# A change to a kernel

A Trainium2 kernel in raw Bass. Each change is traced through the code before it is run; then its result is given, and at the end why.

## The inputs

From the reference program:

~~~python
D_MODEL = 1024
BATCH = 1
SEQ = 256
DEPTH = 2
D_MIX = D_MODEL
DIFF_WIDTH = D_MIX // 2
DSA_WIDTH = D_MIX - DIFF_WIDTH
DIFF_HEADS = 4
DIFF_V_DIM = DIFF_WIDTH // DIFF_HEADS
DIFF_QK_DIM = DIFF_V_DIM // 2
DSA_HEADS = 4
DSA_HEAD_DIM = DSA_WIDTH // DSA_HEADS
IDX_HEADS = 8
IDX_DIM = 64
INDEX_TOPK = 256
ROPE_THETA = 500000.0
ROPE_FRACTION = 4
Q_BLOCK = 128
NORM_EPS = 1e-6
SUBLN_EPS = 1e-5
LN_EPS = 1e-6
SPLIT_SIZES = (
    DIFF_WIDTH, DIFF_WIDTH, DIFF_WIDTH, DIFF_WIDTH,
    DSA_WIDTH, DSA_WIDTH, DSA_WIDTH, DSA_WIDTH,
    IDX_HEADS * IDX_DIM, IDX_DIM, IDX_HEADS,
)
N_IN = sum(SPLIT_SIZES)
SPLIT_OFFSETS = [int(o) for o in np.cumsum(SPLIT_SIZES)[:-1]]
kernel_name = 'hybrid_diffattn_dsa_parallel_heads'
_drawn_inputs = setup_inputs
def setup_inputs(seed: int = 0) -> dict:
    key = jax.random.key(seed)
    ks = jax.random.split(key, 14)
    nrm = jax.random.normal
    f32 = jnp.float32
    return {
        'x': nrm(ks[0], (BATCH, SEQ, D_MODEL), f32),
        'positions': jnp.arange(SEQ, dtype=jnp.int32),
        'pre_norm_w': 1.0 + 0.02 * nrm(ks[1], (DEPTH, D_MODEL), f32),
        'post_norm_w': 1.0 + 0.02 * nrm(ks[2], (DEPTH, D_MODEL), f32),
        'w_in': nrm(ks[3], (DEPTH, D_MODEL, N_IN), f32) * D_MODEL ** -0.5,
        'w_out': nrm(ks[4], (DEPTH, D_MIX, D_MODEL), f32) * D_MIX ** -0.5,
        'lambda_q1': 0.1 * nrm(ks[5], (DEPTH, DIFF_QK_DIM), f32),
        'lambda_k1': 0.1 * nrm(ks[6], (DEPTH, DIFF_QK_DIM), f32),
        'lambda_q2': 0.1 * nrm(ks[7], (DEPTH, DIFF_QK_DIM), f32),
        'lambda_k2': 0.1 * nrm(ks[8], (DEPTH, DIFF_QK_DIM), f32),
        'diff_subln_w': 1.0 + 0.02 * nrm(ks[9], (DEPTH, DIFF_V_DIM), f32),
        'idx_k_norm_w': 1.0 + 0.02 * nrm(ks[10], (DEPTH, IDX_DIM), f32),
        'idx_k_norm_b': 0.02 * nrm(ks[11], (DEPTH, IDX_DIM), f32),
    }
def setup_inputs(seed=0):
    import zlib
    import numpy as np
    out = dict(_drawn_inputs(seed))
    spreads = {}
    factors = {}
    for name, (base, spread) in spreads.items():
        noise = np.random.default_rng([zlib.crc32(name.encode()), seed]).standard_normal(out[name].shape)
        drawn = base * np.exp(spread * noise) if base else spread * noise
        out[name] = __import__('jax').numpy.asarray(drawn.astype(out[name].dtype))
    for name, factor in factors.items():
        out[name] = (out[name] * factor).astype(out[name].dtype)
    return out
~~~

## The kernel

This version passes the check below. Parts that the changes do not touch are left out, as marked.

~~~python
from contextlib import ExitStack
import numpy as np
import concourse.bass as bass
from concourse import mybir
F32 = mybir.dt.float32
F32R = mybir.dt.float32r
I32 = mybir.dt.int32
ALU = mybir.AluOpType
ACT = mybir.ActivationFunctionType
AX = mybir.AxisListType
P = 128
DEPTH = 2
SEQ = 256
D_MODEL = 1024
WIDTH = 512
HEADS = 4
E = WIDTH // HEADS
DIFF_QK = E // 2
IDX_HEADS = 8
IDX_DIM = WIDTH // IDX_HEADS
N_IN = 9 * WIDTH + IDX_DIM + IDX_HEADS
TOPK = min(256, SEQ // 4)
ROPE_THETA = 500000.0
ROPE_FRACTION = 4
NORM_EPS, SUBLN_EPS, LN_EPS = 1e-6, 1e-5, 1e-6
BLOCKS = SEQ // P
KT = D_MODEL // P
FIRST_TILES = 2
SINGLE = 4
SPLIT = WIDTH // 2
CUTS = (slice(0, WIDTH), slice(WIDTH, D_MODEL))
LAST_CUTS = (slice(0, WIDTH), slice(WIDTH, WIDTH + SPLIT), slice(WIDTH + SPLIT, D_MODEL))
WARM_UP = 7
HALF = KT // 2
FREQ_AT = DEPTH * KT + DEPTH + BLOCKS
NEG = -1e30
TAKEN = -3e38
TAKEN_ABOVE = -2e38
IQ, MIXED, DG, SG, DQ, DK, SQ, SK, DV, SV = range(10)
PARTS = (8, 9, 3, 7, 0, 1, 4, 5, 2, 6)
TAIL_N = IDX_DIM + IDX_HEADS
CUT = (TAIL_N + WIDTH) // 2
WIDTHS = [CUT if c in (MIXED, DG) else WIDTH for c in range(10)]
CHUNKS = len(WIDTHS)
assert sum(WIDTHS) == N_IN
IN_UNITS = 2 * CHUNKS
UNITS = IN_UNITS + 4
GROUPS = BLOCKS * CHUNKS
RING = 4
assert UNITS % RING == 0
REST = [(c, b) for c in range(2, CHUNKS) for b in range(BLOCKS)]
def order(layer):
    return ([(0, 0), (0, 1), (1, 0), (1, 1)] if layer == 0 else [(0, 0), (1, 0), (0, 1), (1, 1)]) + REST
def place(layer, chunk, b):
    return order(layer).index((chunk, b))
HD = DIFF_QK // ROPE_FRACTION // 2
HS = E // ROPE_FRACTION // 2
NF = HD + HS
PRE_N = FREQ_AT + NF
XT_N = PRE_N + KT * SEQ
ROW = dict(lq1=DIFF_QK, lk1=DIFF_QK, lq2=DIFF_QK, lk2=DIFF_QK, ik_w=IDX_DIM, ik_b=IDX_DIM,
           post=D_MODEL, lam_init=1, one_minus=1)
AT = {}
for _name, _n in ROW.items():
    AT[_name] = (sum(ROW[x] for x in AT), sum(ROW[x] for x in AT) + _n)
ROW_N = sum(ROW.values())
T_IK, T_DK, T_PD0, T_PD1A, T_SK, T_PD1B = 4, 5, 7, 8, 9, 11
T_MD0, T_MD1, T_MS0, T_MS1 = 12, 13, 14, 15
T_USES = 16
PS0, PS1 = range(3, 5)
LANES = 32
SQUARES = P // LANES
S_IDX, S_DIFF0, S_DIFF1, S_DSA0, S_DSA1 = 0, 6, 8, 12, 13
S_USES = 15
SCORES_IN_O = (2, 3, 8, 9)
SCORES_IN_S = tuple(j for j in range(S_USES) if j not in SCORES_IN_O)
class Count:
    def __init__(self, sem, per_layer, before=0):
        self.sem, self.per_layer, self.before = sem, per_layer, before
    def at(self, layer, n):
        return layer * self.per_layer + (self.before + n)
def build_trunk(nc, x, x_t, rows, w_in, w_out, scratch, out):
    ctx = ExitStack()
    with ctx:
        def sb(name, shape, dt=F32):
            return ctx.enter_context(nc.sbuf_tensor(name, shape, dt))
        def pb(name, shape, dt=F32):
            return ctx.enter_context(nc.psum_tensor(name, shape, dt))
        def sem(name):
            return ctx.enter_context(nc.semaphore(name))
        def count(name, per_layer, before=0):
            return Count(sem(name), per_layer, before)
# ... lines 93 to 96 left out
        h_lo = sb("h_lo", [P, KT, SEQ], F32R)
        m_hi = sb("m_hi", [P, HALF, SEQ], F32R)
        m_lo = sb("m_lo", [P, HALF, SEQ], F32R)
        xres = sb("xres", [P, BLOCKS, D_MODEL])
        gate = sb("gate", [P, BLOCKS, 2, WIDTH])
# ... lines 102 to 107 left out
        ikT = sb("ikT", [P, SEQ])
        dqT = sb("dqT", [P, BLOCKS, HEADS, P])
        dkT = sb("dkT", [P, HEADS, SEQ])
        sqT = sb("sqT", [P, BLOCKS, HEADS, P])
        skT = iqT[:, :, :, :].rearrange("p b f t -> p (b f t)").rearrange("p (f s) -> p f s", f=HEADS)
        xt = sb("xt_pbuf", [P, XT_N])
        pbuf = xt[:, PRE_N:XT_N].rearrange("p (a n) -> p a n", n=WIDTH)
        pT = sb("pT", [P, 3, WIDTH])
        mixn = sb("mixn", [P, 2, WIDTH])
        work = [sb("work0", [P, P]), sb("work1", [P, SEQ])]
        top8 = sb("top8", [P, 8])
# ... lines 119 to 126 left out
        neg_half = st[:, 0:8]
        ms_x, rx, ry = st[:, 8:10], st[:, 10:12], st[:, 14:16]
        ms_o, ro = st[:, 16:24], st[:, 24:32]
        ep = st[:, 32:48]
        lam_s, lam_e, neg_lam = st[:, 48:50], st[:, 50:52], st[:, 52:53]
        ik_st, ik_mv, ik_r, ik_e = st[:, 56:68], st[:, 68:72], st[:, 72:74], st[:, 74:76]
        spare = st[:, 76:77]
        iw = st[:, 80:96]
        neg_max = st[:, 96:112]
        sums = st[:, 112:128]
        inv = st[:, 128:144]
        sum_sq = st[:, 144:152]
        subln = st[:, 152:153]
        rd, rs = st[:, 154:156], st[:, 156:158]
        squares = mixn[:, :, :].rearrange("p b n -> p (b n)")
        prob_buf = {PS0: dkT[:, 0:2, :].rearrange("p f t -> p (f t)"), PS1: dqT[:, :, :, :].rearrange("p b f t -> p (b f t)")}
        A = [pb("bank_a0", [P, WIDTH]), pb("bank_a1", [P, WIDTH])]
        S = [pb("bank_s0", [P, WIDTH]), pb("bank_s1", [P, WIDTH])]
        T = [pb("bank_t0", [P, WIDTH]), pb("bank_t1", [P, WIDTH])]
        O = [pb("bank_o0", [P, WIDTH]), pb("bank_o1", [P, WIDTH])]
        def score_bank(j):
            return O[j % 2] if j in SCORES_IN_O else S[j % 2]
        Y = [A, S]
        raw_landed = [count(f"raw_landed{i}", 16 * (UNITS // RING)) for i in range(RING)]
        hi_done = count("hi_done", UNITS)
        lo_done = count("lo_done", UNITS)
        corner_landed = [sem(f"corner_landed{c}") for c in range(2)]
        corner_hi = [sem(f"corner_hi{c}") for c in range(2)]
        corner_lo = sem("corner_lo")
        tile_landed = {k: sem(f"tile_landed{k}") for k in range(1, SINGLE - 1)}
        tile_hi, tile_lo = sem("tile_hi"), sem("tile_lo")
# ... lines 158 to 171 left out
        out_landed = sem("out_landed")
        t_filled = count("t_filled", T_USES, -T_IK)
        t_drained = count("t_drained", T_USES, -T_IK)
        s_filled = count("s_filled", S_USES)
        s_freed = count("s_freed", S_USES)
# ... lines 177 to 185 left out
        ro_ready = count("ro_ready", 2)
        ik_var = count("ik_var", 1)
        ik_rstd = count("ik_rstd", 1)
        ik_ready = count("ik_ready", 1)
        h_hi_done = count("h_hi_done", 4, -4)
        h_lo_done = count("h_lo_done", 4, -4)
        rope_done = count("rope_done", 5)
        iq_filled, iq_copied = sem("iq_filled"), sem("iq_copied")
        iq_squares, iq_landed = sem("iq_squares"), sem("iq_landed")
        dq_squares, sq_squares = count("dq_squares", 1), count("sq_squares", 1)
        iq_put = sem("iq_put")
        dq_put, sq_put = count("dq_put", 16 * SQUARES), count("sq_put", 16 * SQUARES)
        dq_landed, sq_landed = count("dq_landed", 16), count("sq_landed", 16)
        rq_ready = count("rq_ready", BLOCKS)
        prob_squares = count("prob_squares", 2)
        prob_put = {n: count(f"prob_put{n}", 16 * SQUARES) for n in range(PS0, PS1 + 1)}
        prob_landed = {n: count(f"prob_landed{n}", 16) for n in range(PS0, PS1 + 1)}
        subln_ready = count("subln_ready", 1)
        combined = count("combined", 3)
        mixn_ready = count("mixn_ready", 4, 2)
        lam_summed = count("lam_summed", 1)
        lam_exped = count("lam_exped", 1)
        y_split = sem("y_split")
        ident_ready = sem("ident_ready")
        neg_half_ready = sem("neg_half_ready")
        causal_ready = sem("causal_ready")
        angles_ready = sem("angles_ready")
        trig_ready = sem("trig_ready")
        pool_chain = count("pool_chain", POOL_STEPS)
        dve_chain = count("dve_chain", DVE_STEPS)
        pool_setup = sem("pool_setup")
        ends = (S[1], T[0])
        last_ms = st[:, 153:154]
        def chunk_width(u):
            return WIDTHS[u // 2] if u < IN_UNITS else WIDTH
        def unit(ring, u):
            return ring[:, u % RING, :, 0:chunk_width(u)]
        def weights(layer, u):
            if u < IN_UNITS:
                width = WIDTHS[u // 2]
                k0, c0, w = u % 2 * HALF * P, sum(WIDTHS[:u // 2]), w_in
            else:
                width = WIDTH
                k0, c0, w = (u - IN_UNITS) // 2 * HALF * P, (u - IN_UNITS) % 2 * WIDTH, w_out
            return w[layer, k0:k0 + HALF * P, c0:c0 + width].rearrange("(k p) n -> p k n", p=P)
        def param(name):
            a, b = AT[name]
            return prm[:, a:b]
        def bank_of(layer, g):
            if layer == 0 and g in (2, 3):
                return S[g - 2]
            if layer == 0 and g in (4, 5):
                return O[g - 4]
            return A[g % 2]
# ... lines 240 to 242 left out
        def x_at(k):
            return PRE_N + k * SEQ
        def tile(ring, k):
            return ring[:, 0, k:k + 1, :]
        def corner(ring, c):
            return ring[:, 0, 0, c * SPLIT:(c + 1) * SPLIT]
        def piece(ring, u, i):
            return ring[:, u, FIRST_TILES * i:FIRST_TILES * (i + 1), :]
        y_w = pbuf[:, :, :].rearrange("p (b a) n -> p b (a n)", b=BLOCKS)
        ik_tmp = pbuf[:, 1, 0:2 * BLOCKS * 2 * HD].rearrange("p (t b d) -> p t b d", t=2, b=BLOCKS)
        block = ctx.enter_context(nc.Block())
        @block.sync
        def _(sp):
            cuts = [0, x_at(1)] + [x_at(FIRST_TILES * q) for q in range(1, 4)] + [XT_N]
            def put(n, buf, written):
                for i in range(SQUARES):
                    to = scratch[n].rearrange("(j r) a (i c) -> i r a j c", j=SQUARES, i=SQUARES)[i]
                    sp.dma_start(to, buf[i * LANES:(i + 1) * LANES, :].rearrange("r (a j c) -> r a j c", j=SQUARES, c=LANES)).then_inc(written, 16)
            def put_probs(layer, n):
                sp.wait_ge(prob_squares.sem, prob_squares.at(layer, n - PS0 + 1))
                put(n, prob_buf[n], prob_put[n].sem)
            def get_probs(layer, n):
                sp.wait_ge(prob_put[n].sem, prob_put[n].at(layer, 16 * SQUARES))
                sp.wait_ge(o_filled.sem, o_filled.at(layer, 1 if n == PS0 else 2))
                dst = pT[:, 0, :] if n == PS0 else pT[:, 1:3, :].rearrange("p s n -> p (s n)")
                sp.dma_start(dst, scratch[n].rearrange("p a t -> p (a t)")).then_inc(prob_landed[n].sem, 16)
            def get(n, dst, landed):
                sp.dma_start(dst[:, :, :, :].rearrange("p b f t -> p (b f) t"), scratch[n]).then_inc(landed, 16)
            def turned(i):
                sp.dma_start(xt[:, cuts[i]:cuts[i + 1]], x_t[:, cuts[i]:cuts[i + 1]]).then_inc(xt_landed[i], 16)
            def first_tile(k, landed):
                sp.dma_start(tile(raw, k), weights(0, 0)[:, k:k + 1, :]).then_inc(landed, 16)
            turned(0)
            turned(1)
            first_tile(1, tile_landed[1])
            turned(2)
            first_tile(2, tile_landed[2])
            first_tile(3, raw_landed[0].sem)
            turned(3)
            sp.dma_start(piece(raw, 1, 0), weights(0, 1)[:, 0:FIRST_TILES, :]).then_inc(piece_landed, 16)
            turned(4)
            sp.dma_start(piece(raw, 1, 1), weights(0, 1)[:, FIRST_TILES:HALF, :]).then_inc(raw_landed[1].sem, 16)
            for u in range(2, RING):
                sp.dma_start(unit(raw, u), weights(0, u)).then_inc(raw_landed[u].sem, 16)
            for b in range(BLOCKS):
                sp.dma_start(xres[:, b, :], x[0, b * P:(b + 1) * P, :]).then_inc(x_landed[b], 16)
            for layer in range(DEPTH):
                for u in range(UNITS - RING):
                    if layer and u == 8:
                        sp.wait_ge(iq_squares, 1)
                        put(0, squares, iq_put)
                    if layer and u == 9:
                        sp.wait_ge(iq_put, 16 * SQUARES)
                        get(0, iqT, iq_landed)
                    if u == 13:
                        sp.wait_ge(dq_squares.sem, dq_squares.at(layer, 1))
                        put(1, squares, dq_put.sem)
                    if u == 14:
                        sp.wait_ge(dq_put.sem, dq_put.at(layer, 16 * SQUARES))
                        get(1, dqT, dq_landed.sem)
                    if u == 16:
                        sp.wait_ge(sq_squares.sem, sq_squares.at(layer, 1))
                        put(2, squares, sq_put.sem)
                    if u == 17:
                        sp.wait_ge(sq_put.sem, sq_put.at(layer, 16 * SQUARES))
                        get(2, sqT, sq_landed.sem)
                    sp.wait_ge(lo_done.sem, lo_done.at(layer, u + 1))
                    sp.dma_start(unit(raw, u + RING), weights(layer, u + RING)).then_inc(raw_landed[u % RING].sem, 16)
                    if layer == 0 and u == 1:
                        sp.dma_start(prm[:, :], rows[0:1, :].to_broadcast([P, ROW_N])).then_inc(prm_landed.sem, 16)
                for u in range(RING):
                    if u == 0:
                        put_probs(layer, PS0)
                    if u == 1:
                        get_probs(layer, PS0)
                    if u == 2:
                        put_probs(layer, PS1)
                        get_probs(layer, PS1)
                    if layer < DEPTH - 1:
                        sp.wait_ge(lo_done.sem, lo_done.at(layer, UNITS - RING + u + 1))
                        sp.dma_start(unit(raw, u), weights(layer + 1, u)).then_inc(raw_landed[u].sem, 16)
                if layer < DEPTH - 1:
                    sp.wait_ge(y_read.sem, y_read.at(layer, 2))
                    sp.dma_start(prm[:, :], rows[layer + 1:layer + 2, :].to_broadcast([P, ROW_N])).then_inc(prm_landed.sem, 16)
            for b in range(BLOCKS):
                cuts = LAST_CUTS if b == 1 else CUTS
                for n, part in enumerate(cuts):
                    sp.wait_ge(x_ready.sem, x_ready.at(DEPTH, 2 * b + n + 1))
                    sp.dma_start(out[0, b * P:(b + 1) * P, part], xres[:, b, part]).then_inc(out_landed, 16)
            sp.wait_ge(out_landed, 16 * (len(CUTS) + len(LAST_CUTS)))
        @block.tensor
        def _(pe):
            def turn_x(layer, b):
                for n in range(2):
                    pe.wait_ge(x_ready.sem, x_ready.at(layer, 2 * b + n + 1))
                    pe.wait_ge(t_drained.sem, t_drained.at(layer, 2 * b + n - 1))
                    for k in range(HALF):
                        at = (HALF * n + k) * P
                        mm = pe.transpose(T[n][:, k * P:(k + 1) * P], xres[:, b, at:at + P], ident[:, :])
                    mm.then_inc(t_filled.sem, 1)
            def body(layer):
                def bank_t(j):
                    if layer or j >= T_IK + 2:
                        pe.wait_ge(t_drained.sem, t_drained.at(layer, j - 1))
                    return T[j % 2]
                def bank_s(j):
                    if j < 2:
                        pe.wait_ge(y_read.sem, y_read.at(layer, 0))
                    elif j == 2:
                        pe.wait_ge(mixn_ready.sem, mixn_ready.at(layer, 0))
                    elif j in SCORES_IN_S:
                        before = max(i for i in SCORES_IN_S if i < j and i % 2 == j % 2)
                        pe.wait_ge(s_freed.sem, s_freed.at(layer, before + 1))
                    return score_bank(j)
                def turn(j, parts):
                    bank = bank_t(j)
                    for n, part in enumerate(parts):
                        mm = pe.transpose(bank[:, n * P:(n + 1) * P], part, ident[:, :])
                    mm.then_inc(t_filled.sem, 1)
                def turn_nat(j, slot, rope):
                    pe.wait_ge(rope_done.sem, rope_done.at(layer, rope))
                    for n in range(2):
                        turn(j + n, [nat[:, slot, b, f * P:(f + 1) * P] for f in (2 * n, 2 * n + 1) for b in range(BLOCKS)])
# ... lines 366 to 384 left out
                def opening():
                    def step(x, w, b, ks, stop=False, part=slice(0, WIDTH)):
                        for k in ks:
                            mm = pe.matmul(A[b][:, part], x[:, k, b * P:(b + 1) * P], w[:, k // HALF, k % HALF, part],
                                           start=x is h_hi and w is w_hi and k == 0 and part.start == 0, stop=stop and k == KT - 1)
                        return mm
# ... lines 391 to 440 left out
                def first(g):
                    if layer == 0 and g < 6:
                        pass
                    elif layer == 0 and g < 8:
                        pe.wait_ge(proj_moved.sem, proj_moved.at(layer, g - 5))
                    elif g < 2:
                        pe.wait_ge(y_read.sem, y_read.at(layer, -1))
                    else:
                        pe.wait_ge(proj_moved.sem, proj_moved.at(layer, g - 1))
                    mm = part_of(g, 0)
                    if order(layer)[g][1] == 1:
                        mm.then_inc(first_half_used.sem, 1)
                def second(g):
                    part_of(g, 1).then_inc(proj_done.sem, 1)
# ... lines 455 to 472 left out
                def dsa_scores(j, b, heads):
                    bank, n = bank_s(j), P * (b + 1)
                    for i, h in enumerate(heads):
                        mm = pe.matmul(bank[:, i * n:(i + 1) * n], sqT[:, b, h, :],
                                       skT[:, h, 0:n], start=True, stop=True)
                    mm.then_inc(s_filled.sem, 1)
                def turn_probs(j, use, b, heads):
                    n = P * (b + 1)
                    turn(j, [pbuf[:, use % 4, i * n + t * P:i * n + (t + 1) * P] for i in range(heads) for t in range(b + 1)])
                def values(o, b, v, tiles, moved):
                    pe.wait_ge(proj_moved.sem, proj_moved.at(layer, moved))
                    pe.wait_ge(mixn_ready.sem, mixn_ready.at(layer, o - 1))
                    for h, parts in enumerate(tiles):
                        for t, part in enumerate(parts):
                            mm = pe.matmul(O[o % 2][:, h * E:(h + 1) * E], part, v[:, t, h * E:(h + 1) * E],
                                           start=(t == 0), stop=(t == len(parts) - 1))
                    mm.then_inc(o_filled.sem, 1)
                def slot(i, n):
                    return pT[:, i, n * P:(n + 1) * P]
                def turn_mix(j, i, o):
                    pe.wait_ge(mixn_ready.sem, mixn_ready.at(layer, o + 1))
                    turn(j, [mixn[:, i, k * P:(k + 1) * P] for k in range(HALF)])
                def out_part(half, b, n):
                    x_hi, x_lo = (m_hi, m_lo) if half == 0 else (h_hi, h_lo)
                    u, tok = IN_UNITS + 2 * half + n, slice(b * P, (b + 1) * P)
                    split = layer == DEPTH - 1 and (b, n) == (1, 1)
                    pe.wait_ge(lo_done.sem, lo_done.at(layer, u + 1))
                    for j, bank in enumerate(ends if split else Y[b][n:n + 1]):
                        width = SPLIT if split else WIDTH
                        part = slice(j * width, (j + 1) * width)
                        for i, (x, w) in enumerate(((x_hi, w_hi), (x_lo, w_hi), (x_hi, w_lo))):
                            for kk in range(HALF):
                                mm = pe.matmul(bank[:, 0:width], x[:, kk, tok], w[:, u % RING, kk, part],
                                               start=half == 0 and i == 0 and kk == 0,
                                               stop=half == 1 and i == 2 and kk == HALF - 1)
                        if split and half == 1 and j == 0:
                            mm.then_inc(y_split, 1)
                    return mm
# ... lines 511 to 533 left out
                first(8)
                pe.wait_ge(t_drained.sem, t_drained.at(layer, T_IK + 1))
                if layer:
                    pe.wait_ge(iq_landed, 16)
# ... lines 538 to 552 left out
                first(13)
                pe.wait_ge(t_drained.sem, t_drained.at(layer, T_DK + 2))
                pe.wait_ge(dq_landed.sem, dq_landed.at(layer, dq_landed.per_layer))
                diff_scores(6, 0, range(HEADS))
                diff_scores(8, 1, (0, 1))
                second(13)
# ... lines 559 to 561 left out
                pe.wait_ge(combined.sem, combined.at(layer, 1))
                turn_probs(T_PD0, 6, 0, HEADS)
                diff_scores(10, 1, (2, 3))
                second(15)
# ... lines 566 to 572 left out
                turn_probs(T_PD1B, 10, 1, 2)
                pe.wait_ge(t_drained.sem, t_drained.at(layer, T_SK + 2))
                pe.wait_ge(sq_landed.sem, sq_landed.at(layer, sq_landed.per_layer))
                dsa_scores(12, 0, range(HEADS))
                pe.wait_ge(t_drained.sem, t_drained.at(layer, T_PD0 + 1))
                values(0, 0, v_diff, [[slot(0, h)] for h in range(HEADS)], place(layer, DV, 0) + 1)
                second(17)
                first(18)
                dsa_scores(13, 1, (0, 1))
                dsa_scores(14, 1, (2, 3))
                pe.wait_ge(t_drained.sem, t_drained.at(layer, T_PD1B + 1))
                values(1, 1, v_diff, [[slot(1 + h // 2, 2 * (h % 2) + t) for t in range(2)] for h in range(HEADS)],
                       place(layer, DV, 1) + 1)
                second(18)
                turn_mix(T_MD0, 0, 0)
                first(19)
                second(19)
                turn_mix(T_MD1, 1, 1)
                pe.wait_ge(prob_landed[PS0].sem, prob_landed[PS0].at(layer, 16))
                values(2, 0, v_dsa, [[slot(0, h)] for h in range(HEADS)], place(layer, SV, 0) + 1)
                pe.wait_ge(t_drained.sem, t_drained.at(layer, T_MD0 + 1))
                out_part(0, 0, 0)
                turn_mix(T_MS0, 0, 2)
                pe.wait_ge(proj_moved.sem, proj_moved.at(layer, GROUPS))
                out_part(0, 0, 1)
                pe.wait_ge(t_drained.sem, t_drained.at(layer, T_MS0 + 1))
                out_part(1, 0, 0)
                pe.wait_ge(prob_landed[PS1].sem, prob_landed[PS1].at(layer, 16))
                values(3, 1, v_dsa, [[slot(1 + h // 2, 2 * (h % 2) + t) for t in range(2)] for h in range(HEADS)],
                       place(layer, SV, 1) + 1)
                out_part(1, 0, 1).then_inc(y_done.sem, 1)
                pe.wait_ge(t_drained.sem, t_drained.at(layer, T_MD1 + 1))
                out_part(0, 1, 0).then_inc(out_unit_used.sem, 1)
                turn_mix(T_MS1, 1, 3)
                out_part(0, 1, 1).then_inc(out_unit_used.sem, 1)
                pe.wait_ge(t_drained.sem, t_drained.at(layer, T_MS1 + 1))
                out_part(1, 1, 0).then_inc(out_unit_used.sem, 1)
                if layer < DEPTH - 1:
                    turn_x(layer + 1, 0)
                out_part(1, 1, 1).then_inc(y_done.sem, 1)
            pe.wait_ge(warm_ready, 1)
            for _ in range(WARM_UP):
                pe.matmul(O[0][:, 0:P], mixn[:, 0, 0:P], mixn[:, 0, 0:P], start=True, stop=True)
            pe.wait_ge(ident_ready, 1)
            for layer in range(DEPTH):
                body(layer)
        @block.scalar
        def _(act):
            def split_hi(layer, u):
                if u >= RING:
                    v = u - RING
                    if v % 2 == 0:
                        act.wait_ge(first_half_used.sem, first_half_used.at(layer, v // 2 + 1))
                    else:
                        act.wait_ge(proj_done.sem, proj_done.at(layer, place(layer, v // 2, 1) + 1))
                act.wait_ge(raw_landed[u % RING].sem, raw_landed[u % RING].at(layer, 16 * (u // RING + 1)))
                act.activation(unit(w_hi, u), unit(raw, u), ACT.Copy).then_inc(hi_done.sem, 1)
            def x_hi(layer, b):
                for n in range(2):
                    j = 2 * b + n
                    act.wait_ge(t_drained.sem, t_drained.at(layer, j + 1))
                    act.activation(h_hi[:, HALF * n:HALF * (n + 1), b * P:(b + 1) * P],
                                   pT[:, j % 3, :].rearrange("p (k t) -> p k t", k=HALF), ACT.Copy).then_inc(h_hi_done.sem, 1)
            def square_x(layer, b):
                if layer:
                    act.wait_ge(x_ready.sem, x_ready.at(layer, 2 * b + 2))
                else:
                    act.wait_ge(x_landed[b], 16)
                act.activation(nat[:, b, :, :].rearrange("p a n -> p (a n)"), xres[:, b, :], ACT.Square,
                               accum_out=ms_x[:, b:b + 1]).then_inc(x_squared.sem, 1)
            def turned(k):
                act.activation(h_hi[:, k, :], xt[:, x_at(k):x_at(k + 1)], ACT.Copy, scale=pre[:, 0, k:k + 1]).then_inc(turned_hi, 1)
            def high(part, landed, done):
                act.wait_ge(landed, 16)
                act.activation(part(w_hi), part(raw), ACT.Copy).then_inc(done, 1)
# ... lines 648 to 671 left out
                def relu(j):
                    act.wait_ge(s_filled.sem, s_filled.at(layer, j + 1))
                    if j >= 4:
                        act.wait_ge(idx_used.sem, idx_used.at(layer, j - 3))
                    act.activation(pbuf[:, j % 4, :], score_bank(j)[:, :], ACT.Relu).then_inc(s_freed.sem, 1)
                def exps(j, b, n_rows):
                    n, r = P * (b + 1), 4 * (j % 4)
                    act.wait_ge(s_freed.sem, s_freed.at(layer, j + 1))
                    for i in range(n_rows):
                        terms = pbuf[:, j % 4, i * n:(i + 1) * n]
                        ins = act.activation(terms, terms, ACT.Exp, scale=-1.0,
                                             bias=neg_max[:, r + i:r + i + 1], accum_out=sums[:, r + i:r + i + 1])
                    ins.then_inc(exps_done.sem, 1)
                def square_o(b):
                    act.wait_ge(o_filled.sem, o_filled.at(layer, b + 1))
                    for h in range(HEADS):
                        ins = act.activation(mixn[:, b, h * E:(h + 1) * E], O[b][:, h * E:(h + 1) * E], ACT.Square,
                                             accum_out=ms_o[:, HEADS * b + h:HEADS * b + h + 1])
                    ins.then_inc(o_squared.sem, 1)
                def square_y(b, n):
                    def square(bank, width, total, at=0):
                        act.activation(nat[:, b, n, at:at + width], bank[:, 0:width], ACT.Square, scale=D_MODEL ** -0.5,
                                       accum_out=total).then_inc(y_squared.sem, 1)
# ... lines 695 to 819 left out
        def _(dve):
            steps = [0]
            def split_lo(layer, u):
                dve.wait_ge(hi_done.sem, hi_done.at(layer, u + 1))
                dve.tensor_tensor(unit(w_lo, u), unit(raw, u), unit(w_hi, u).bitcast(F32), ALU.subtract).then_inc(lo_done.sem, 1)
            def drain_x(layer, b):
                for n in range(2):
# ... lines 827 to 831 left out
                    dve.tensor_tensor(pT[:, j % 3, :].rearrange("p (k t) -> p k t", k=HALF),
                                      T[j % 2][:, :].rearrange("p (k t) -> p k t", k=HALF), w, ALU.mult).then_inc(t_drained.sem, 1)
                for n in range(2):
                    j = 2 * b + n
                    dve.wait_ge(h_hi_done.sem, h_hi_done.at(layer, j + 1))
                    part = (slice(None), slice(HALF * n, HALF * (n + 1)), slice(b * P, (b + 1) * P))
                    dve.tensor_tensor(h_lo[part], pT[:, j % 3, :].rearrange("p (k t) -> p k t", k=HALF),
                                      h_hi[part].bitcast(F32), ALU.subtract).then_inc(h_lo_done.sem, 1)
            def body(layer):
                steps[0] = 0
                def mark(ins):
                    steps[0] += 1
                    ins.then_inc(dve_chain.sem, 1)
                def settle():
                    dve.wait_ge(dve_chain.sem, dve_chain.at(layer, steps[0]))
                def link(ins):
                    mark(ins)
                    settle()
                def drain(j, dst, scale=None):
                    dve.wait_ge(t_filled.sem, t_filled.at(layer, j + 1))
                    if scale is None:
                        ins = dve.tensor_copy(dst, T[j % 2][:, 0:dst.free_size()])
                    else:
                        ins = dve.tensor_scalar(dst, T[j % 2][:, :], scale, None, ALU.mult)
                    ins.then_inc(t_drained.sem, 1)
                def drain_pair(j, dst, scale=None):
                    for n in range(2):
                        drain(j + n, dst[:, 2 * n:2 * n + 2, :].rearrange("p f t -> p (f t)"), scale)
                def turn_squares(slot, rope, done):
                    dve.wait_ge(rope_done.sem, rope_done.at(layer, rope))
                    dve.transpose(squares, nat[:, slot, :, :].rearrange("p b n -> p (b n)")).then_inc(done, 1)
                def turn_probs(n, use):
                    dve.wait_ge(exps_done.sem, exps_done.at(layer, use + 1 - S_DIFF0))
                    probs = pbuf[:, 0, :] if n == PS0 else pbuf[:, 1:3, :].rearrange("p s n -> p (s n)")
                    dve.transpose(prob_buf[n], probs).then_inc(prob_squares.sem, 1)
                def drain_mix(j, dst_hi, dst_lo, b, weight=None):
                    dve.wait_ge(t_filled.sem, t_filled.at(layer, j + 1))
                    part = (slice(None), slice(0, HALF), slice(b * P, (b + 1) * P))
                    src = T[j % 2][:, :].rearrange("p (k t) -> p k t", k=HALF)
                    if weight is None:
                        link(dve.tensor_copy(dst_hi[part], src))
                        ins = dve.tensor_tensor(dst_lo[part], src, dst_hi[part].bitcast(F32), ALU.subtract)
                    else:
                        link(dve.tensor_scalar(dst_hi[part], src, weight, None, ALU.mult))
                        ins = dve.scalar_tensor_tensor(out=dst_lo[part], in0=src, scalar=weight, in1=dst_hi[part].bitcast(F32),
                                                       op0=ALU.mult, op1=ALU.subtract)
                    ins.then_inc(t_drained.sem, 1)
                def index_key():
                    dve.wait_ge(proj_moved.sem, proj_moved.at(layer, place(layer, MIXED, 1) + 1))
                    for b in range(BLOCKS):
                        mark(dve.bn_stats(ik_st[:, 6 * b:6 * b + 6], ikn[:, b, 0:IDX_DIM]))
                    mark(dve.tensor_scalar(iw.rearrange("p (b h) -> p b h", b=BLOCKS), ikn[:, :, IDX_DIM:IDX_DIM + IDX_HEADS],
                                           IDX_HEADS ** -0.5 * IDX_DIM ** -0.5, None, ALU.mult))
                    settle()
                    for b in range(BLOCKS):
                        ins = dve.bn_aggr(ik_mv[:, 2 * b:2 * b + 2], ik_st[:, 6 * b:6 * b + 6])
                        if b == 0:
                            mark(ins)
                    ins.then_inc(ik_var.sem, 1)
                    dve.wait_ge(ik_rstd.sem, ik_rstd.at(layer, 1))
                    k = ik2[:, :, 0, :]
                    for b in range(BLOCKS):
                        mark(dve.tensor_scalar(ik2[:, b, 0, :], ikn[:, b, 0:IDX_DIM], ik_mv[:, 2 * b:2 * b + 1],
                                               ik_r[:, b:b + 1], ALU.subtract, ALU.mult))
                    settle()
                    wide = [P, BLOCKS, IDX_DIM]
                    link(dve.tensor_tensor(k, k, param("ik_w")[:, None, :].to_broadcast(wide), ALU.mult))
                    link(dve.tensor_tensor(k, k, param("ik_b")[:, None, :].to_broadcast(wide), ALU.add))
                    cos = tab[:, 0, :].rearrange("p (b h d) -> p b h d", b=BLOCKS, d=2 * HD)[:, :, 0, :]
                    sin = tab[:, 1, :].rearrange("p (b h d) -> p b h d", b=BLOCKS, d=2 * HD)[:, :, 0, :]
                    c = ik_tmp[:, 0]
                    s = ik_tmp[:, 1]
                    mark(dve.tensor_tensor(c, k[:, :, 0:2 * HD], cos, ALU.mult))
                    mark(dve.tensor_tensor(s[:, :, 0:HD], k[:, :, HD:2 * HD], sin[:, :, 0:HD], ALU.mult))
                    mark(dve.tensor_tensor(s[:, :, HD:2 * HD], k[:, :, 0:HD], sin[:, :, HD:2 * HD], ALU.mult))
                    settle()
                    link(dve.tensor_tensor(k[:, :, 0:2 * HD], c, s, ALU.add))
                    dve.tensor_copy(ik2[:, :, 1, :], k).then_inc(ik_ready.sem, 1)
                def index_sum(j, b, heads):
# ... lines 911 to 921 left out
                def choose(b, rounds):
                    for _ in range(rounds):
                        link(dve.max(top8[:, :], work[b][:, :]))
                        link(dve.match_replace(work[b][:, :], top8[:, :], work[b][:, :], TAKEN))
                def mask_unchosen(b):
                    link(dve.tensor_scalar(work[b][:, :], work[b][:, :], TAKEN_ABOVE, NEG, ALU.is_gt, ALU.mult))
                    if b == 0:
                        link(dve.tensor_tensor(work[b][:, :], work[b][:, :], causal[:, P:SEQ], ALU.min))
# ... lines 930 to 953 left out
                def gated(o, scalars):
                    b, mixer = o % 2, o // 2
                    for h in range(HEADS):
                        part = slice(h * E, (h + 1) * E)
                        ins = dve.scalar_tensor_tensor(out=mixn[:, b, part], in0=O[b][:, part], scalar=scalars[h],
                                                       in1=gate[:, b, mixer, part], op0=ALU.mult, op1=ALU.mult)
                    ins.then_inc(mixn_ready.sem, 1)
                def gate_diff(b):
                    dve.wait_ge(ro_ready.sem, ro_ready.at(layer, b + 1))
                    gated(b, [ro[:, HEADS * b + h:HEADS * b + h + 1] for h in range(HEADS)])
                def gate_dsa(b):
                    for use in ((12,), (13, 14))[b]:
                        r, n = 4 * (use % 4), 4 if b == 0 else 2
                        mark(dve.reciprocal(inv[:, r:r + n], sums[:, r:r + n]))
                    settle()
                    dve.wait_ge(o_filled.sem, o_filled.at(layer, 3 + b))
                    gated(2 + b, [inv[:, (h if b == 0 else 4 * (1 + h // 2) + h % 2):][:, 0:1] for h in range(HEADS)])
                def weight_y(b):
                    def weigh(bank, part):
                        return dve.tensor_tensor(y_w[:, b, part], bank[:, 0:part.stop - part.start], param("post")[:, part], ALU.mult)
                    dve.wait_ge(y_squared.sem, y_squared.at(layer, 2 * b + 1))
                    weigh(Y[b][0], slice(0, WIDTH))
                    if layer == DEPTH - 1 and b == 1:
                        dve.wait_ge(y_squared.sem, y_squared.at(layer, 4))
                        weigh(ends[0], slice(WIDTH, WIDTH + SPLIT))
                        dve.wait_ge(y_squared.sem, y_squared.at(layer, 5))
                        ins = weigh(ends[1], slice(WIDTH + SPLIT, D_MODEL))
                    else:
                        dve.wait_ge(y_squared.sem, y_squared.at(layer, 2 * b + 2))
                        ins = weigh(Y[b][1], slice(WIDTH, D_MODEL))
                    ins.then_inc(y_read.sem, 1)
                def residual(b):
                    dve.wait_ge(y_read.sem, y_read.at(layer, b + 1))
                    dve.wait_ge(ry_ready.sem, ry_ready.at(layer, b + 1))
                    for part in (LAST_CUTS if layer == DEPTH - 1 and b == 1 else CUTS):
                        dve.scalar_tensor_tensor(out=xres[:, b, part], in0=y_w[:, b, part], scalar=ry[:, b:b + 1],
                                                 in1=xres[:, b, part], op0=ALU.mult, op1=ALU.add).then_inc(x_ready.sem, 1)
# ... lines 991 to 1023 left out
                if layer:
                    dve.wait_ge(iq_put, 16 * SQUARES)
                turn_squares(1, 2, dq_squares.sem)
                choose(0, 4)
# ... lines 1028 to 1038 left out
                dve.wait_ge(lam_exped.sem, lam_exped.at(layer, 1))
                link(dve.tensor_tensor(neg_lam, lam_e[:, 1:2], lam_e[:, 0:1], ALU.subtract))
                link(dve.tensor_tensor(neg_lam, neg_lam, param("lam_init"), ALU.subtract))
                combine(6, 0, HEADS, 0)
                mask_scores(8, 1, 2, causal[:, :])
                mask_scores(9, 1, 2, causal[:, :])
                dve.wait_ge(dq_put.sem, dq_put.at(layer, 16 * SQUARES))
                turn_squares(1, 4, sq_squares.sem)
                split_lo(layer, 16)
# ... lines 1048 to 1057 left out
                drain_pair(T_SK, skT)
                split_lo(layer, 18)
                drain(T_PD1B, pT[:, 2, :])
                mask_scores(12, 0, 4, work[0][:, :])
                split_lo(layer, 19)
                turn_probs(PS0, 12)
                split_lo(layer, 20)
                gate_diff(0)
                split_lo(layer, 21)
                mask_scores(13, 1, 2, work[1][:, :])
                mask_scores(14, 1, 2, work[1][:, :])
                turn_probs(PS1, 14)
                dve.wait_ge(subln_ready.sem, subln_ready.at(layer, 1))
                drain_mix(T_MD0, m_hi, m_lo, 0, subln)
                gate_diff(1)
                split_lo(layer, 22)
                gate_dsa(0)
                drain_mix(T_MD1, m_hi, m_lo, 1, subln)
                drain_mix(T_MS0, h_hi, h_lo, 0)
                split_lo(layer, 23)
                gate_dsa(1)
                weight_y(0)
                residual(0)
                drain_mix(T_MS1, h_hi, h_lo, 1)
                if layer < DEPTH - 1:
                    split_lo(layer + 1, 0)
                    split_lo(layer + 1, 1)
                    drain_x(layer + 1, 0)
                weight_y(1)
                if layer < DEPTH - 1:
                    split_lo(layer + 1, 2)
                residual(1)
                assert steps[0] == DVE_STEPS, steps[0]
            dve.memset(mixn[:, 0, 0:P], 0.0).then_inc(warm_ready, 1)
            dve.nop().then_inc(out_unit_used.sem, out_unit_used.before)
            dve.nop().then_inc(y_done.sem, y_done.before)
            dve.nop().then_inc(y_read.sem, y_read.before)
            dve.nop().then_inc(mixn_ready.sem, mixn_ready.before)
            def low_turned(k):
                dve.wait_ge(turned_hi, k + 1)
                dve.scalar_tensor_tensor(out=h_lo[:, k, :], in0=xt[:, x_at(k):x_at(k + 1)], scalar=pre[:, 0, k:k + 1],
                                         in1=h_hi[:, k, :].bitcast(F32), op0=ALU.mult, op1=ALU.subtract).then_inc(turned_lo, 1)
            def low(part, hi, n, done):
                dve.wait_ge(hi, n)
                dve.tensor_tensor(part(w_lo), part(raw), part(w_hi).bitcast(F32), ALU.subtract).then_inc(done, 1)
            dve.wait_ge(corner_landed[0], 16)
            dve.tensor_copy(corner(w_hi, 0), corner(raw, 0)).then_inc(corner_hi[0], 1)
# ... lines 1105 to 1123 left out
        def _(pool):
            steps, setup = [0], [0]
            def root_x(layer, b):
                pool.wait_ge(x_squared.sem, x_squared.at(layer, b + 1))
                mean = ep[:, 4 + b:5 + b]
                pool.tensor_scalar(mean, ms_x[:, b:b + 1], 1.0 / D_MODEL, NORM_EPS, ALU.mult, ALU.add).then_inc(mean_ready.sem, 1)
                pool.wait_ge(mean_ready.sem, mean_ready.at(layer, b + 1))
                pool.tensor_tensor(rx[:, b:b + 1], mean, neg_half[:, 0:1], ALU.pow).then_inc(rx_ready.sem, 1)
                pool.wait_ge(rx_ready.sem, rx_ready.at(layer, b + 1))
                pool.tensor_scalar(rd[:, b:b + 1], rx[:, b:b + 1], DIFF_QK ** -0.5, None, ALU.mult)
                pool.tensor_scalar(rs[:, b:b + 1], rx[:, b:b + 1], E ** -0.5, None, ALU.mult).then_inc(rq_ready.sem, 1)
            def settle_setup(ins):
                setup[0] += 1
                ins.then_inc(pool_setup, 1)
                pool.wait_ge(pool_setup, setup[0])
# ... lines 1139 to 1166 left out
            def body(layer):
                steps[0] = 0
                def link(ins):
                    steps[0] += 1
                    ins.then_inc(pool_chain.sem, 1)
                    pool.wait_ge(pool_chain.sem, pool_chain.at(layer, steps[0]))
                def inverse_root(dst, src, floor, tmp, signal):
                    link(pool.tensor_tensor(tmp, src, floor, ALU.add))
                    pool.tensor_tensor(dst, tmp, neg_half[:, 0:dst.free_size()], ALU.pow).then_inc(signal.sem, 1)
# ... lines 1176 to 1193 left out
                pool.wait_ge(prm_landed.sem, prm_landed.at(layer, 16))
                pool.tensor_scalar(subln, subln_in[:, layer:layer + 1], param("one_minus"), E ** 0.5, ALU.mult, ALU.mult).then_inc(subln_ready.sem, 1)
                pool.wait_ge(ik_var.sem, ik_var.at(layer, 1))
                link(pool.tensor_scalar(ik_e, ik_mv[:, 1:4:2], LN_EPS, None, ALU.add))
# ... lines 1198 to 1234 left out
DVE_STEPS = 81
POOL_STEPS = 22
def kernel(x, positions, pre_norm_w, post_norm_w, w_in, w_out, lambda_q1, lambda_k1, lambda_q2, lambda_k2,
# ... lines 1238 to 1241 left out
    freqs = np.concatenate([np.float32(ROPE_THETA) ** (-np.arange(0, 2 * n, 2, dtype=np.float32) / np.float32(2 * n))
                            for n in (HD, HS)]).astype(np.float32)[None, :]
    init = [0.8 - 0.6 * math.exp(-0.3 * layer) for layer in range(DEPTH)]
    consts = np.array([[v, 1.0 - v] for v in init], np.float32)
    f = np.ascontiguousarray
    x_t = np.asarray(x).reshape(SEQ, KT, P).transpose(2, 1, 0).reshape(P, KT * SEQ)
    pos = f(np.asarray(positions).reshape(BLOCKS, P).T).view(np.float32)
    w_cols = np.concatenate([np.asarray(w_in)[:, :, p * WIDTH:min((p + 1) * WIDTH, N_IN)] for p in PARTS], axis=2)
    arrays = {
        "x": f(x), "x_t": f(np.concatenate([np.asarray(pre_norm_w).reshape(DEPTH * KT, P).T, np.asarray(diff_subln_w).T, pos,
                                                        np.broadcast_to(freqs, (P, NF)), x_t], axis=1)),
        "rows": f(np.concatenate([np.asarray(a) for a in (lambda_q1, lambda_k1, lambda_q2, lambda_k2,
                                                          idx_k_norm_w, idx_k_norm_b, post_norm_w)] + [consts], axis=1)),
        "w_in": f(w_cols), "w_out": f(w_out),
    }
    nc = bacc.Bacc("TRN2", target_bir_lowering=False, num_devices=1)
    args = [nc.dram_tensor(f"in_{name}", a.shape, mybir.dt.from_np(a.dtype), kind="ExternalInput").ap() for name, a in arrays.items()]
    result = nc.dram_tensor("out", (1, SEQ, D_MODEL), F32, kind="ExternalOutput").ap()
    scratch = [nc.dram_tensor(f"turned{i}", (P, HEADS if i == PS0 else BLOCKS * HEADS, P), F32).ap() for i in range(PS1 + 1)]
    build_trunk(nc, *args, scratch, result)
    r = run_bass_kernel_spmd(nc, [{f"in_{name}": a for name, a in arrays.items()}], core_ids=[0])
    return r.results[0]["out"]
~~~

## The check

Each version is built for the chip and then run in the instruction-level simulator with its race detector on. The run must end, and the outputs must be finite and agree with the reference within bounds. A version can fail by a data race, a semaphore race, a deadlock, NaN or inf, wrong values, a read of memory that it has not written, or a refusal by the build. The simulator fills memory that was never written with NaN and refuses most reads of bytes that still belong to an earlier tile.

## Change 1, to the kernel above

~~~diff
--- before.py
+++ after.py
@@ -65,9 +65,9 @@
     AT[_name] = (sum(ROW[x] for x in AT), sum(ROW[x] for x in AT) + _n)
 ROW_N = sum(ROW.values())
 T_IK, T_DK, T_PD0, T_PD1A, T_SK, T_PD1B = 4, 5, 7, 8, 9, 11
-T_MD0, T_MD1, T_MS0, T_MS1 = 12, 13, 14, 15
-T_USES = 16
-PS0, PS1 = range(3, 5)
+T_MD0, T_MS0, T_MS1 = 12, 13, 14
+T_USES = 15
+PS0, MD1S, PS1 = range(3, 6)
 LANES = 32
 SQUARES = P // LANES
 S_IDX, S_DIFF0, S_DIFF1, S_DSA0, S_DSA1 = 0, 6, 8, 12, 13
@@ -139,6 +139,7 @@
         subln = st[:, 152:153]
         rd, rs = st[:, 154:156], st[:, 156:158]
         squares = mixn[:, :, :].rearrange("p b n -> p (b n)")
+        mix_buf, mix_turned = (sqT[:, i, :, :].rearrange("p f t -> p (f t)") for i in range(2))
         prob_buf = {PS0: dkT[:, 0:2, :].rearrange("p f t -> p (f t)"), PS1: dqT[:, :, :, :].rearrange("p b f t -> p (b f t)")}
         A = [pb("bank_a0", [P, WIDTH]), pb("bank_a1", [P, WIDTH])]
         S = [pb("bank_s0", [P, WIDTH]), pb("bank_s1", [P, WIDTH])]
@@ -198,8 +199,10 @@
         dq_landed, sq_landed = count("dq_landed", 16), count("sq_landed", 16)
         rq_ready = count("rq_ready", BLOCKS)
         prob_squares = count("prob_squares", 2)
-        prob_put = {n: count(f"prob_put{n}", 16 * SQUARES) for n in range(PS0, PS1 + 1)}
-        prob_landed = {n: count(f"prob_landed{n}", 16) for n in range(PS0, PS1 + 1)}
+        prob_put = {n: count(f"prob_put{n}", 16 * SQUARES) for n in (PS0, PS1)}
+        prob_landed = {n: count(f"prob_landed{n}", 16) for n in (PS0, PS1)}
+        mix_squares, mix_put, mix_landed = count("mix_squares", 1), count("mix_put", 16 * SQUARES), count("mix_landed", 16)
+        mix_split = count("mix_split", 1)
         subln_ready = count("subln_ready", 1)
         combined = count("combined", 3)
         mixn_ready = count("mixn_ready", 4, 2)
@@ -259,7 +262,7 @@
                     to = scratch[n].rearrange("(j r) a (i c) -> i r a j c", j=SQUARES, i=SQUARES)[i]
                     sp.dma_start(to, buf[i * LANES:(i + 1) * LANES, :].rearrange("r (a j c) -> r a j c", j=SQUARES, c=LANES)).then_inc(written, 16)
             def put_probs(layer, n):
-                sp.wait_ge(prob_squares.sem, prob_squares.at(layer, n - PS0 + 1))
+                sp.wait_ge(prob_squares.sem, prob_squares.at(layer, 1 if n == PS0 else 2))
                 put(n, prob_buf[n], prob_put[n].sem)
             def get_probs(layer, n):
                 sp.wait_ge(prob_put[n].sem, prob_put[n].at(layer, 16 * SQUARES))
@@ -317,7 +320,12 @@
                         get_probs(layer, PS0)
                     if u == 2:
                         put_probs(layer, PS1)
+                        sp.wait_ge(mix_squares.sem, mix_squares.at(layer, 1))
+                        put(MD1S, mix_buf, mix_put.sem)
                         get_probs(layer, PS1)
+                    if u == 3:
+                        sp.wait_ge(mix_put.sem, mix_put.at(layer, 16 * SQUARES))
+                        sp.dma_start(mix_turned, scratch[MD1S].rearrange("p a t -> p (a t)")).then_inc(mix_landed.sem, 16)
                     if layer < DEPTH - 1:
                         sp.wait_ge(lo_done.sem, lo_done.at(layer, UNITS - RING + u + 1))
                         sp.dma_start(unit(raw, u), weights(layer + 1, u)).then_inc(raw_landed[u].sem, 16)
@@ -587,7 +595,6 @@
                 turn_mix(T_MD0, 0, 0)
                 first(19)
                 second(19)
-                turn_mix(T_MD1, 1, 1)
                 pe.wait_ge(prob_landed[PS0].sem, prob_landed[PS0].at(layer, 16))
                 values(2, 0, v_dsa, [[slot(0, h)] for h in range(HEADS)], place(layer, SV, 0) + 1)
                 pe.wait_ge(t_drained.sem, t_drained.at(layer, T_MD0 + 1))
@@ -601,7 +608,7 @@
                 values(3, 1, v_dsa, [[slot(1 + h // 2, 2 * (h % 2) + t) for t in range(2)] for h in range(HEADS)],
                        place(layer, SV, 1) + 1)
                 out_part(1, 0, 1).then_inc(y_done.sem, 1)
-                pe.wait_ge(t_drained.sem, t_drained.at(layer, T_MD1 + 1))
+                pe.wait_ge(mix_split.sem, mix_split.at(layer, 1))
                 out_part(0, 1, 0).then_inc(out_unit_used.sem, 1)
                 turn_mix(T_MS1, 1, 3)
                 out_part(0, 1, 1).then_inc(out_unit_used.sem, 1)
@@ -876,6 +883,16 @@
                         ins = dve.scalar_tensor_tensor(out=dst_lo[part], in0=src, scalar=weight, in1=dst_hi[part].bitcast(F32),
                                                        op0=ALU.mult, op1=ALU.subtract)
                     ins.then_inc(t_drained.sem, 1)
+                def turn_mix():
+                    dve.wait_ge(mixn_ready.sem, mixn_ready.at(layer, 2))
+                    dve.transpose(mix_buf, mixn[:, 1, :]).then_inc(mix_squares.sem, 1)
+                def split_mix():
+                    dve.wait_ge(mix_landed.sem, mix_landed.at(layer, 16))
+                    part = (slice(None), slice(0, HALF), slice(P, 2 * P))
+                    src = mix_turned.rearrange("p (k t) -> p k t", k=HALF)
+                    link(dve.tensor_scalar(m_hi[part], src, subln, None, ALU.mult))
+                    dve.scalar_tensor_tensor(out=m_lo[part], in0=src, scalar=subln, in1=m_hi[part].bitcast(F32),
+                                             op0=ALU.mult, op1=ALU.subtract).then_inc(mix_split.sem, 1)
                 def index_key():
                     dve.wait_ge(proj_moved.sem, proj_moved.at(layer, place(layer, MIXED, 1) + 1))
                     for b in range(BLOCKS):
@@ -1070,11 +1087,12 @@
                 dve.wait_ge(subln_ready.sem, subln_ready.at(layer, 1))
                 drain_mix(T_MD0, m_hi, m_lo, 0, subln)
                 gate_diff(1)
+                turn_mix()
+                gate_dsa(0)
                 split_lo(layer, 22)
-                gate_dsa(0)
-                drain_mix(T_MD1, m_hi, m_lo, 1, subln)
                 drain_mix(T_MS0, h_hi, h_lo, 0)
                 split_lo(layer, 23)
+                split_mix()
                 gate_dsa(1)
                 weight_y(0)
                 residual(0)
@@ -1257,7 +1275,7 @@
     nc = bacc.Bacc("TRN2", target_bir_lowering=False, num_devices=1)
     args = [nc.dram_tensor(f"in_{name}", a.shape, mybir.dt.from_np(a.dtype), kind="ExternalInput").ap() for name, a in arrays.items()]
     result = nc.dram_tensor("out", (1, SEQ, D_MODEL), F32, kind="ExternalOutput").ap()
-    scratch = [nc.dram_tensor(f"turned{i}", (P, HEADS if i == PS0 else BLOCKS * HEADS, P), F32).ap() for i in range(PS1 + 1)]
+    scratch = [nc.dram_tensor(f"turned{i}", (P, HEADS if i in (PS0, MD1S) else BLOCKS * HEADS, P), F32).ap() for i in range(PS1 + 1)]
     build_trunk(nc, *args, scratch, result)
     r = run_bass_kernel_spmd(nc, [{f"in_{name}": a for name, a in arrays.items()}], core_ids=[0])
     return r.results[0]["out"]
~~~

### Trace

**Step 1. The diff, in order.**
- Constants: `T_MD1` goes. `T_MS0` changes from 14 to 13, `T_MS1` from 15 to 14, and `T_USES` from 16 to 15. `MD1S` = 4 is added and `PS1` becomes 5.
- `mix_buf` and `mix_turned` are views of `sqT[:, 0]` and `sqT[:, 1]`, each [128, 512].
- Semaphores: `mix_squares`, `mix_put`, `mix_landed`, `mix_split`; the prob dictionaries are keyed by (3, 5).
- `put_probs` target becomes 1 or 2.
- SP tail: at `u == 2` it puts `mix_buf` to `scratch[4]`; at `u == 3` it loads `mix_turned`.
- PE: `turn_mix(T_MD1, 1, 1)` goes; the wait on `T_MD1 + 1` becomes a wait on `mix_split`.
- DVE: `turn_mix` and `split_mix` are added, `gate_dsa(0)` moves before `split_lo(22)`, and `drain_mix(T_MD1...)` goes.
- Scratch: entry 4 has shape (128, 4, 128).

**Step 2. Counts of the T semaphores.** `Count.at` gives `layer * 15 + (n - 4)`. Layer 0 counts uses 4 to 14, which is 11 increments, and `at(0, 15)` = 11. Layer 1 starts at `at(1, 0)` = 11 and ends at `at(1, 15)` = 26. That is 15 more increments, for uses 0 to 14. The numbering is consistent, and no wait asks for more than is supplied.

**Step 3. Banks after renumbering.** `return T[j % 2]` now places use 12 in T[0], use 13 (`T_MS0`) in T[1] and use 14 (`T_MS1`) in T[0]. Before, `T_MS0` was in T[0] and `T_MS1` in T[1]. `bank_t(13)` waits for `t_drained.at(layer, 12)`, so use 11, the previous T[1] user, is drained. `bank_t(14)` waits for 13, so use 12 is drained. Entry into these banks is protected.

**Step 4. Does an odd `T_USES` break the next layer's `turn_x`?** Use 0 of layer 1 writes T[0]. Its wait is `at(1, -1)` = 10, which covers only layer 0's use 13. The last T[0] user is use 14. PE, however, has already passed `pe.wait_ge(t_drained.sem, t_drained.at(layer, T_MS1 + 1))`, two statements earlier. That is value 11, so use 14 is drained. Use 1 writes T[1], whose last user, 13, is drained too. This suspicion closes.

**Step 5. Who else uses T[0]?** `ends = (S[1], T[0])` is the destination of the split output in the last layer. `split = layer == DEPTH - 1 and (b, n) == (1, 1)`. For layer 1, `out_part(0, 1, 1)` runs j = 0 into S[1][:, 0:256] and j = 1 into T[0][:, 0:256]. The first j = 1 matmul has `start=half == 0 and i == 0 and kk == 0`, which is true, so it overwrites.

PE's order is:
- `pe.wait_ge(mix_split.sem, ...)`, `out_part(0, 1, 0)`
- `turn_mix(T_MS1, 1, 3)`: four transposes now into T[0][:, 0:512], then `t_filled`
- `out_part(0, 1, 1)`: matmuls into T[0][:, 0:256]
- only then `pe.wait_ge(t_drained.sem, t_drained.at(layer, T_MS1 + 1))`

The reader is DVE's `drain_mix(T_MS1, h_hi, h_lo, 1)`, with `src = T[j % 2]` = T[0]. It reads all 512 columns twice, once for `dst_hi` and once for `dst_lo`.

**Step 6. Does any wait hold `out_part(0, 1, 1)` until that drain?** Its only wait is `lo_done.at(layer, u + 1)` with u = 20 + 0 + 1 = 21, hence count 22. `split_lo(layer, 21)` precedes `gate_dsa(0)` on DVE, far before the drain. `turn_mix` itself waits on `mixn_ready` at 4, from `gate_dsa(1)`, and on use 12's drain; both precede the drain of use 14. After `gate_dsa(1)`, DVE still runs `weight_y(0)` and `residual(0)`, so PE has time to reach the T[0] matmuls first. PE's in-order execution orders its own transposes and matmuls, not the DVE read. The Trainium skill's PSUM page states that a TensorE write and a VectorE read of one bank and quadrant must be semaphore-guarded, since hardware neither arbitrates nor stalls. Here nothing orders the two.

In the old numbering `T_MS1` was in T[1], while T[0]'s last reader, `T_MS0`, was awaited before `out_part(1, 0, 0)`. The shift by one removed that separation. In layer 0 `split` is false and Y[1][1] = S[1] is written, so the conflict appears only in layer 1.

**Step 7. Would an earlier hang hide it?** `gate_dsa(0)` waits for `o_filled` 3, from `values(2)`. That needs `prob_landed[PS0]`, put at SP `u == 0` and fetched at `u == 1`. In layer 0 SP must pass `lo_done` 21 in between, and `split_lo(20)` precedes `gate_dsa(0)`. SP's `u == 2` block needs `prob_squares` 2, `mix_squares` and `o_filled` 2; the first two are DVE instructions issued before `gate_dsa(0)`, and `values(1)` supplies the third. SP's `u == 3` load follows `lo_done` 23, supplied by `split_lo(22)`, which does not need `mix_landed`. `drain_mix(T_MS0)` needs `out_part(0, 0, 0)`, with `lo_done` 21. `split_mix` then gets its load, and PE's `mix_split` wait comes after `values(3)`. No cycle appears.

**Step 8. Are the `sqT` views free?** The last score reads are uses 12 to 14. Before `turn_mix`, DVE's `turn_probs(PS1, 14)` waits on `exps_done` for use 14; `exps` waits on `s_freed`, following the masked scores (the body of `mask_scores` is left out). The load into `mix_turned` follows `mix_put`, hence the transpose. Next, `gate_dsa(1)` overwrites `mixn[:, 1]` only after `split_mix` waited for `mix_landed`, so the transpose has finished reading. These accesses close.

**Step 9. Layout, legality and step count.** `dve.transpose` writes 32×32 blocks. `put` issues four DMAs of 16, so `mix_put` reaches 64 per layer. `scratch[4]` has a = 4, like the PS0 entry, and the load gives feature partitions and token columns. `split_mix` repeats the arithmetic of `drain_mix`, with operands starting at partition 0. One `link` replaces one `link`, so `DVE_STEPS` = 81 still holds. Writes to `m_hi` and `m_lo` are published by `mix_split` before PE reads.

**Step 10. Weighing.** The new DRAM route holds up. The certain fault is the unordered pair in layer 1: PE's `out_part(0, 1, 1)` matmuls into T[0] against DVE's `drain_mix(T_MS1)` read of T[0]. The ordering is absent on every schedule, so the race detector should report it; corrupted outputs would be the secondary effect. The forecast is a data race.

Verdict before the run: it fails with a data race (chance of passing: 3 in 100).

### Result

The version failed with a data race.

~~~text
PsumBankConflict: PSUM bank conflict (core 0): DVE READ(bank_t0) and the earlier PE WRITE(bank_t0) both use PSUM bank 4, partitions 0-31, and nothing orders them: the earlier instruction is PE instruction #1381 and engine DVE is only synchronized with PE instructions through #1365.
Prior Instruction I-2058 :  PE Matmult out=[dt.float32@bank_t0_set:[[512, 128], [1, 256]]] in=[dt.float32r@w_hi_set+3840:[[8192, 128], [1, 256]], dt.float32r@m_hi_set+896:[[1024, 128], [1, 128]]] start_tensor_calc=False stop_tensor_calc=False tile_size=(128, 128) tile_position=(0, 0) 
Current Instruction I-3244 : DVE TensorCopy wait:S[t_filled]>=26 out=[dt.float32r@h_hi_set+128:[[2048, 128], [256, 4], [1, 128]]] in=[dt.float32@bank_t0_set:[[512, 128], [1, 512]]]  update:S[dve_chain]++1
~~~

## Trying a fix

Steps 5 and 6 found this: instruction #1381 is `out_part(0, 1, 1)` into `ends[1]`; t_filled 26 is `T_MS1`, and #1365 only its transposes. A repair can keep the split output off T[0]. T[1] serves: PE has already awaited its last reader, `T_MS0`.

~~~diff
--- before.py
+++ after.py
@@ -218,5 +218,5 @@
         dve_chain = count("dve_chain", DVE_STEPS)
         pool_setup = sem("pool_setup")
-        ends = (S[1], T[0])
+        ends = (S[1], T[1])
         last_ms = st[:, 153:154]
         def chunk_width(u):
~~~

Before `out_part(1, 0, 0)`, PE waits for `T_MS0`'s drain, so T[1] is free before the split output starts. Use 14 stays in T[0], and no later use follows in the last layer. `weight_y` follows `ends`; the left-out ACT squaring likely does too. No count changes. The message lies near the end of layer 1, so little is left to hide a second fault; a hard-coded T[0] in unseen lines is the main risk. Chance of passing: 93 in 100.

The patched version passed the check.

The pass confirms that moving the second half of the split output to T[1] leaves no fault that the check finds; the patched version was not run on a chip. The patch cures the fault: the read and the matmuls use different banks, and no wait is added. It gives up no overlap and no part of the change. The wait for `T_MS1 + 1` could instead move before `out_part(0, 1, 1)`, at the price of more order. That ACT's squaring of the halves follows `ends` was a guess at left-out lines.

## Why change 1 failed

The deciding rule is the message's bank rule, also on the Trainium skill's page "PSUM — Partial Sum Buffer": guard by bank and quadrant. Before the change, `T_MS1` was in T[1], and the wait for `T_MS0` before `out_part(1, 0, 0)` cleared T[0]. A chip is harmed (not run): nothing orders the pair, and a matmul that lands first overwrites columns the drain still needs; overlap raises the collision error.

The trace in hindsight. The forecast was right, and steps 5 and 6 decided it. Step 2 had the count that the DVE read waits for. Step 8 leans on `mask_scores`, whose body is left out, and says so. The pass of the patched version, which changes only `ends`, settles for the simulator the doubts of steps 7 to 9: no hang, no race on the `sqT` views, correct layout and step count.

To carry over. When a change adds a use to a sequence that alternates banks by parity, or removes one from it, recompute the bank of every later use, and compare it with each place that names a bank directly, such as `ends`, and with the wait that cleared that bank.
